# Modulated block with mLSTM heads, S5 scan and gated convolutional FFN

A Trainium2 kernel in Tile, and a series of changes to it. Each change is traced through the code, then its result is given.

The kernel normalises 512 tokens of width 1024, modulates them with columns computed from `c`, and feeds the result to an input projection, four mLSTM heads, a chunked S5 scan, a gated mix and a convolutional FFN. Most large products are split into high and low F32R parts and summed by three matmuls in `mm3`. Eight calls of `kstep` accumulate the first six projection blocks in the banks `acc0`, and the token list `SEQ` then interleaves further projections with the generator streams for S5 and for the heads. Tiles made by `tl` belong to a tag with a fixed number of slots (`BUFS` or a `bufs` argument), in SBUF or in the eight PSUM banks `acc`, `s5` and `hd`. The scheduler derives waits from the recorded reads and writes of each tile, so data order follows the code while ready work may move.

## The inputs

The reference program's inputs, by name, type and shape:

~~~text
x: float32 [1, 512, 1024]
c: float32 [1, 1024]
w_ada: float32 [1, 1024, 6144]
b_ada: float32 [1, 6144]
w_in: float32 [1, 1024, 4616]
b_in: float32 [1, 4616]
w_mlstm_conv: float32 [1, 4, 1024]
b_mlstm_conv: float32 [1, 1024]
w_mlstm_q: float32 [1, 4, 256, 128]
w_mlstm_k: float32 [1, 4, 256, 128]
mlstm_norm_gain: float32 [1, 1024]
w_mlstm_down: float32 [1, 1024, 1024]
s5_lam_re: float32 [1, 32, 64]
s5_lam_im: float32 [1, 32, 64]
s5_log_dt: float32 [1, 32]
s5_b_re: float32 [1, 32, 64, 16]
s5_b_im: float32 [1, 32, 64, 16]
s5_c_re: float32 [1, 32, 16, 64]
s5_c_im: float32 [1, 32, 16, 64]
s5_d: float32 [1, 512]
w_s5_glu: float32 [1, 512, 2048]
w_mix_out: float32 [1, 1024, 1024]
ln1_gain: float32 [1, 1024]
ln1_bias: float32 [1, 1024]
w_ffn_up: float32 [1, 1024, 5632]
w_ffn_conv: float32 [1, 3, 2816]
b_ffn_conv: float32 [1, 2816]
w_ffn_down: float32 [1, 2816, 1024]
ln2_gain: float32 [1, 1024]
ln2_bias: float32 [1, 1024]
~~~

## The kernel

This version passes the check below. Parts that the changes do not touch are left out, as marked.

~~~python
import math
from contextlib import ExitStack
import numpy as np
import concourse.bass as bass
import concourse.tile as tile
from concourse import mybir
F32 = mybir.dt.float32
F32R = mybir.dt.float32r
I32 = mybir.dt.int32
AF = mybir.ActivationFunctionType
ALU = mybir.AluOpType
PSUM = bass.MemoryType.PSUM
P = 128
S = 512
D = 1024
KD = 8
NT = 4
H = 4
QK = 128
VD = 256
VX = 258
G5 = 32
C5 = 16
N5 = 64
T5 = 8
K5 = 64
NG = 16
FH = 2816
NF = 22
NXM0 = 6
EPS = 1e-5
ALPHA = 2.0 ** 0.25
GELU_C = math.sqrt(2.0 / math.pi)
GELU_S = math.sqrt(0.044715)
BIG = 12582912.0
COLS = {}
def _col(name, n):
    COLS[name] = (sum(v[1] for v in COLS.values()), n)
for _n, _k in (("c", 8), ("ada1", 16), ("b_in", 36), ("b_gate", 8), ("cw", 32), ("cb", 8), ("gain", 8), ("d", 4),
               ("ada2", 16), ("fw", 66), ("fb", 22),
               ("mask", 16), ("selg", 8)):
    _col(_n, _k)
NCOLS = sum(v[1] for v in COLS.values())
def pack(i):
    f = np.float32
    a = {k: np.asarray(v) for k, v in i.items()}
    o = {}
    o["x"] = a["x"][0]
    wa = a["w_ada"][0].reshape(KD, P, 6, KD, P)
    o["wa1"] = wa[:, :, [1, 0]].transpose(3, 1, 0, 2, 4).reshape(KD, P, KD * 2 * P)
    o["wa2"] = wa[:, :, [4, 3, 2, 5]].reshape(KD, P, 4 * D)
    perm = np.arange(S).reshape(4, KD, C5).transpose(0, 2, 1).reshape(-1)
    w_in = a["w_in"][0]
    b_in = a["b_in"][0]
    o_i = 2 * D
    o_us = o_i + 8
    o_ga = o_us + S
    gg = np.arange(2 * D).reshape(2, KD, P).transpose(1, 0, 2).reshape(-1) + o_ga
    order = np.concatenate([o_us + perm, np.arange(o_i), gg])
    wt = w_in[:, order].reshape(KD, P, 36, P)
    bmain = b_in[order]
    o["w0"] = wt[:, :, :NXM0].reshape(KD, P, NXM0 * P)
    o["win"] = wt[:, :, NXM0:].transpose(2, 1, 0, 3).reshape(36 - NXM0, P, D)
    wg = np.zeros((KD, P, 32), f)
    wg[:, :, :8] = w_in[:, o_i:o_us].reshape(KD, P, 8)
    o["wg"] = wg.transpose(1, 0, 2).reshape(P, KD * 32)
    wq = a["w_mlstm_q"][0].reshape(2, 2, 2, P, QK)
    wk = a["w_mlstm_k"][0].reshape(2, 2, 2, P, QK)
    o["wqk"] = np.stack([wq, wk], 2).transpose(0, 4, 1, 2, 3, 5).reshape(2, P, D)
    o["wdn"] = a["w_mlstm_down"][0].reshape(KD, P, KD, P).transpose(2, 1, 0, 3).reshape(KD, P, D)
    o["wglu"] = a["w_s5_glu"][0][perm].reshape(4, P, 2, KD, P).transpose(3, 1, 2, 0, 4).reshape(KD, P, D)
    o["wmix"] = a["w_mix_out"][0].reshape(KD, P, D)
    o["wup"] = a["w_ffn_up"][0].reshape(KD, P, 2, NF, P).transpose(3, 2, 1, 0, 4).reshape(2 * NF, P, D)
    o["wfd"] = a["w_ffn_down"][0].reshape(NF, P, D)
    cols = np.zeros((P, NCOLS), f)
    def put(name, v):
        s, n = COLS[name]
        cols[:, s:s + n] = v
    ada = a["b_ada"][0].reshape(6, KD, P)
    put("c", a["c"][0].reshape(KD, P).T)
    put("ada1", ada[[1, 0]].transpose(2, 0, 1).reshape(P, 16))
    put("ada2", ada[[4, 3]].transpose(2, 0, 1).reshape(P, 16))
    put("b_in", bmain.reshape(36, P).T)
    put("b_gate", np.broadcast_to(b_in[o_i:o_us], (P, 8)))
    put("cw", a["w_mlstm_conv"][0].reshape(4, KD, P).transpose(2, 0, 1).reshape(P, 32))
    put("cb", a["b_mlstm_conv"][0].reshape(KD, P).T)
    put("gain", a["mlstm_norm_gain"][0].reshape(KD, P).T)
    put("d", a["s5_d"][0][perm].reshape(4, P).T)
    put("fw", a["w_ffn_conv"][0].reshape(3, NF, P).transpose(2, 0, 1).reshape(P, 66))
    put("fb", a["b_ffn_conv"][0].reshape(NF, P).T)
    o["rows"] = np.stack([ada[2].reshape(-1), ada[5].reshape(-1), a["ln1_gain"][0], a["ln1_bias"][0],
                          a["ln2_gain"][0], a["ln2_bias"][0]])
    lam = np.zeros((P, 3, NG), f)
    lam[:, 0] = a["s5_lam_re"][0].reshape(NG, P).T
    lam[:, 1] = a["s5_lam_im"][0].reshape(NG, P).T
    lam[:, 2] = np.repeat(a["s5_log_dt"][0].reshape(NG, 2).T, N5, 0)
    o["lam"] = lam.reshape(P, 3 * NG)
    bc = np.stack([np.stack([a["s5_b_re"][0], a["s5_b_im"][0]]),
                   np.stack([a["s5_c_re"][0], a["s5_c_im"][0]]).transpose(0, 1, 3, 2)])
    o["s5bc"] = bc.reshape(2, 2, 4, 4, P, C5).transpose(4, 2, 0, 1, 3, 5).reshape(P, 4, 256)
    o["ident"] = np.eye(P, dtype=f)
    mk = np.zeros((P, 16), f)
    mk[np.arange(16), np.arange(16)] = 1.0
    mk[32 + np.arange(16), np.arange(16)] = 1.0
    put("mask", mk)
    sg = np.zeros((P, 8), f)
    for j in range(8):
        sg[j::32, j] = 1.0
    put("selg", sg)
    o["cols"] = cols
    sh = np.zeros((P, T5, P), f)
    for t in range(T5):
        for s in range(t + 1):
            for q in range(C5):
                sh[(t - s) * C5 + q, t, (T5 - 1 - s) * C5 + q] = 1.0
    o["shift"] = sh.reshape(P, T5 * P)
    return {k: np.ascontiguousarray(v) for k, v in o.items()}
MIXB = ("s5", "hd", "hd", "acc")
FDB = ("acc", "s5", "hd", "hd")
NS = 4
M1 = 2
M2 = 2
MKR = 6
PF = 1
G2J = 19
FJ = 21
QUICK = (1, 3)
LAST = ((0, 0, 512), (1, 0, 256), (1, 256, 512))
SEQ = """
# ... lines 130 to 134 left out
""".split()
BUFS = dict(w=2, wh=3, wl=3, hp=8, hx=17, gab=4, s5b=5, s5h=8, hb=6, hh=7, acc=2, s5=2, hd=4)
def build(tc, nc, h):
    with ExitStack() as ctx:
        _build(ctx, tc, nc, h)
def _build(ctx, tc, nc, h):
    V, A, T, GP = nc.vector, nc.scalar, nc.tensor, nc.gpsimd
    sb = ctx.enter_context(tc.tile_pool(name="sb", bufs=1))
    ps = ctx.enter_context(tc.tile_pool(name="ps", bufs=1, space=PSUM))
    uid = [0]
    def tl(tag, shape, dt=F32, bufs=None, pool=None):
        uid[0] += 1
        return (pool or sb).tile(list(shape), dt, tag=tag, name=f"{tag}_{uid[0]}", bufs=bufs or BUFS[tag])
    def const(shape, dt=F32):
        uid[0] += 1
        return sb.tile(list(shape), dt, name="k_%d" % uid[0])
    def bank(tag):
        return tl(tag, [P, 512], pool=ps)
    def acc():
        return bank("acc")
    def big(shape=(P, D), dt=F32, tag="hb"):
        return tl(tag, shape, dt)
    def hx(n=512, dt=F32, parts=P, tag="hx"):
        return tl(tag, [P, 516], dt)[:parts, :n]
    def hh(n=512, dt=F32, parts=P):
        return hx(n, dt, parts, "hh")
    def s5h(n=512, dt=F32):
        return hx(n, dt, P, "s5h")
    def dma(o, i):
        return nc.sync.dma_start(o, i)
    def ts(o, i, a, b=None, op0=ALU.mult, op1=None):
        if op1 is None:
            V.tensor_scalar(o, i, a, None, op0=op0)
        else:
            V.tensor_scalar(o, i, a, b, op0=op0, op1=op1)
    def stt(o, i0, s, i1, op0=ALU.mult, op1=ALU.add, acc=None):
        if acc is None:
            V.scalar_tensor_tensor(o, i0, s, i1, op0=op0, op1=op1)
        else:
            V.scalar_tensor_tensor(o, i0, s, i1, op0=op0, op1=op1, accum_out=acc)
    def tt(o, a, b, op=ALU.mult):
        V.tensor_tensor(o, a, b, op=op)
    def sub(o, a, b):
        V.tensor_tensor(o, a, b, op=ALU.subtract)
    def f32(ap):
        return ap.bitcast(F32)
    def wload(ap, n=D, tag="w"):
        w = big(tag=tag)
        dma(w[:, :n], ap)
        return w
    def split_into(hi, lo, x):
        A.copy(hi, x)
        sub(lo, x, f32(hi))
    def wsplit(ap, n=D, tags=("wh", "wl"), w=None):
        w = wload(ap, n) if w is None else w
        wh, wl = (big(dt=F32R, tag=t) for t in tags)
        split_into(wh[:, :n], wl[:, :n], w[:, :n])
        return wh, wl
    def new_pair(tag):
        if tag in ("hx", "hh", "s5h"):
            return tl(tag, [P, 516], F32R)[:, :512], tl(tag, [P, 516], F32R)[:, :512]
        t = big((P, 2, 512), F32R, tag)
        return t[:, 0, :], t[:, 1, :]
    def pair_of(x, tag):
        p = new_pair(tag)
        split_into(p[0], p[1], x)
        return p
    def mm3(o, wh, wl, xh, xl, first, last):
        T.matmul(o, lhsT=wh, rhs=xh, start=first, stop=False)
        T.matmul(o, lhsT=wh, rhs=xl, start=False, stop=False)
        T.matmul(o, lhsT=wl, rhs=xh, start=False, stop=last)
    cols = const([P, NCOLS])
    dma(cols, h["cols"])
    xt = []
    for t in range(NT):
        xt.append(wload(h["x"][t * P:(t + 1) * P, :], tag="gab"))
    def wa_load(j):
        return [wload(h["wa1"][j, :, i * D:(i + 1) * D], tag="hb") for i in range(2)]
    def w0_load(j):
        return wload(h["w0"][j], NXM0 * P)
    was = wa_load(0)
    w0 = w0_load(0)
    ident = const([P, P])
    dma(ident, h["ident"])
    lam = const([P, 3, NG])
    dma(lam.rearrange("p a b -> p (a b)"), h["lam"])
    wgt = hx(256)
    dma(wgt, h["wg"])
    def col(name, j=0, n=1, parts=P):
        s = COLS[name][0] + j
        return cols[:parts, s:s + n]
    nhalf = const([P, 4])
    GP.memset(nhalf, -0.5)
    onec = const([P, 2])
    GP.memset(onec[:, 0:1], 1.0)
    GP.memset(onec[:, 1:2], 0.0)
    def rstd_of(out, var, n):
        GP.tensor_scalar(out, var, EPS, None, op0=ALU.add)
        GP.tensor_tensor(out, out, nhalf[:, :n], op=ALU.pow)
    def stats(x):
        mv = tl("mv", [P, 2], bufs=4)
        st = tl("st", [P, 2, 6], bufs=4)
        for n in range(2):
            V.bn_stats(st[:, n, :], x[n])
        V.bn_aggr(mv, st.rearrange("p a b -> p (a b)"))
        rs = tl("rs", [P, 1], bufs=4)
        rstd_of(rs, mv[:, 1:2], 1)
        return mv[:, 0:1], rs
    th = const([P, 8])
    A.activation(th, col("c", 0, 8), AF.Tanh, scale=0.5)
    ca = const([P, 8])
    stt(ca, th, 1.0, col("c", 0, 8), ALU.add, ALU.mult)
    ts(ca, ca, 0.5)
    crep = hx(256).rearrange("p (a b) -> p a b", a=8)
    V.tensor_copy(crep, ca[:, :, None].to_broadcast([P, 8, 32]))
    bhalf = const([P, 36])
    ts(bhalf, col("b_in", 0, 36), 0.5)
    for x in xt:
        mu, rs = stats([x[:, :512], x[:, 512:]])
        nb = tl("nb", [P, 1], bufs=4)
        stt(nb, mu, -1.0, rs, ALU.mult, ALU.mult)
        A.activation(x, x, AF.Identity, bias=nb, scale=rs)
    sc1, sh1 = const([P, 8]), const([P, 8])
    def ada1_mm(j, wa):
        pa = bank("s5")
        for kc in range(KD):
            q = kc % 4
            w = wa[kc // 4]
            T.matmul(pa[32 * q:32 * q + 32, 0:256], lhsT=crep[:, kc, :], rhs=w[:, 256 * q:256 * q + 256],
                     start=kc < 4, stop=kc >= 4)
        pc = hh(256)
        A.copy(pc, pa[:, 0:256])
        return pa, pc
    def ada1_cols(j, pa, pc):
        for i in range(2):
            T.transpose(pa[:, 256 + i * P:256 + (i + 1) * P], pc[:, i * P:(i + 1) * P], ident)
        r = tl("adr", [P, 2], bufs=2)
        V.reduce_sum(r, pa[:, 256:512].rearrange("p (i g e) -> p i g e", i=2, g=4)[:, :, :, 0], axis=mybir.AxisListType.X)
        stt(sc1[:, j:j + 1], r[:, 0:1], 1.0, col("ada1", j), ALU.add, ALU.add)
        tt(sh1[:, j:j + 1], r[:, 1:2], col("ada1", 8 + j), ALU.add)
    hj, hp = [], []
    def htr(j):
        pt = bank("s5")
        for t in range(NT):
            T.transpose(pt[:, t * P:(t + 1) * P], xt[t][:, j * P:(j + 1) * P], ident)
        x = hx()
        A.activation(x, pt, AF.Identity, bias=sh1[:, j:j + 1], scale=sc1[:, j:j + 1])
        hj.append(x)
        hp.append(pair_of(x, "hp"))
    def gts(o, i, a, b=None, op0=ALU.mult, op1=None):
        if op1 is None:
            GP.tensor_scalar(o, i, a, None, op0=op0)
        else:
            GP.tensor_scalar(o, i, a, b, op0=op0, op1=op1)
    def gtt(o, a, b, op=ALU.mult):
        GP.tensor_tensor(o, a, b, op=op)
    def exp_acc(o, x, n):
        a, r, q = (tl("ea%d" % i, [P, 16], bufs=1)[:, :n] for i in range(3))
        ib = tl("eai", [P, 16], I32, bufs=1)[:, :n]
        ts(a, x, 1.4426950408889634, BIG, ALU.mult, ALU.add)
        ts(a, a, -BIG, -126.0, ALU.add, ALU.max)
        ts(a, a, 127.0, None, ALU.min)
        stt(r, a, -0.693145751953125, x)
        stt(r, a, -1.42860682030941723212e-6, r)
        ts(q, r, 1.0 / 5040)
        for k in (720.0, 120.0, 24.0, 6.0, 2.0, 1.0):
            stt(q, q, 1.0 / k, r, ALU.add, ALU.mult)
        ts(ib, a, 127.0, 8388608.0, ALU.add, ALU.mult)
        stt(o, q, 1.0, ib.bitcast(F32), ALU.add, ALU.mult)
    prm = {}
    sgn = const([P, 2, NG])
    GP.memset(sgn[:, 0, :], -1.0)
    GP.memset(sgn[:, 1, :], 1.0)
    def pt16():
        return const([P, NG])
    def pc16():
        return const([P, 2, NG])
    def pair_b(x):
        return x[:, None, :].to_broadcast([P, 2, NG])
    def s5_scalars():
        lr, li = lam[:, 0, :], lam[:, 1, :]
        t16 = [pt16() for _ in range(3)]
        tc2 = pc16()
        def signed(c):
            o = pc16()
            gtt(o, pair_b(c[:, 1, :]), sgn)
            return o
        def csq(c, n):
            o = pc16()
            gtt(tc2, c[:, ::-1, :], n)
            gtt(o, c, pair_b(c[:, 0, :]))
            gtt(o, o, tc2, ALU.add)
            return o
        def unit(c):
            gtt(tc2, c, c)
            gtt(t16[0], tc2[:, 0, :], tc2[:, 1, :], ALU.add)
            gts(t16[0], t16[0], -0.5, 1.5, ALU.mult, ALU.add)
            gtt(c, c, pair_b(t16[0]))
# ... lines 333 to 413 left out
    def cmul(dst, x, cs, g4, conj, m):
        c, n = cs
        t = s5h()[:, :8 * m].rearrange("p (r a b) -> p r a b", r=2, a=4)
        n = n[:, ::-1, g4] if conj else n[:, :, g4]
        tt(t, x[:, ::-1], n[:, :, :, None].to_broadcast([P, 2, 4, m]))
        tt(dst, x, c[:, 0:1, g4][:, :, :, None].to_broadcast([P, 2, 4, m]))
        tt(dst, dst, t, ALU.add)
    shr = [None]
    def s5_params(q, out):
# ... lines 423 to 433 left out
        AB = big((P, 2, 4, P), tag="s5b")
# ... lines 435 to 443 left out
        G = big((P, 2, 4, P), tag="s5b")
# ... lines 445 to 457 left out
        K = s5h(256, F32R).rearrange("p (a b) -> p a b", a=2)
        A.copy(K[:, 0, :], pk[:, P:2 * P])
        sub(K[:, 1, :], pk[:, P:2 * P], f32(K[:, 0, :]))
        TT = big((P, 8, T5, C5), tag="s5b")
        for b in range(2):
            pq = bank("s5")
            for i in range(4):
                o = pq[:, i * P:(i + 1) * P]
                T.matmul(o, lhsT=shr[0][:, 4 * b + i, :], rhs=K[:, 0, :], start=True, stop=False)
                T.matmul(o, lhsT=shr[0][:, 4 * b + i, :], rhs=K[:, 1, :], start=False, stop=True)
            A.copy(TT[:, :, 4 * b:4 * b + 4, :], pq.rearrange("p (t g c) -> p g t c", t=4, c=C5))
        yield
        F = big((P, 2, 4, P), tag="s5b")
        cmul(F[:, :, :, :C5], ct, prm["apow"][0], g4, True, C5)
        for i, a_ in enumerate(prm["apow"]):
            n = C5 << i
            cmul(F[:, :, :, n:2 * n], F[:, :, :, :n], a_, g4, True, n)
        yield
        E = s5h().rearrange("p (r g k) -> p r g k", r=2, k=K5)
        t = s5h().rearrange("p (r g k) -> p r g k", r=2, k=K5)
        lo8, hi8 = prm["e8"]
        E5, t5 = (x.rearrange("p r g (i l) -> p r g i l", l=8) for x in (E, t))
        for ri in range(2):
            lv = [lo8[:, k, g4, None, :].to_broadcast([P, 4, 8, 8]) for k in (ri, 1 - ri)]
            hv = [hi8[:, k, g4, :, None].to_broadcast([P, 4, 8, 8]) for k in range(2)]
            tt(E5[:, ri], lv[0], hv[0])
            tt(t5[:, ri], lv[1], hv[1])
            tt(E[:, ri], E[:, ri], t[:, ri], ALU.add if ri else ALU.subtract)
        rho = s5h().rearrange("p (r g k) -> p r g k", r=2, k=K5)
        GP.tensor_copy(rho, prm["m8"][:, None, g4, None].to_broadcast([P, 2, 4, K5]))
        GP.memset(rho[:, :, :, 0:1], 0.0)
        out[q] = (TT, G, F, E, rho)
        yield
    def gelu2(o, x, alloc):
        a = alloc()
        A.activation(a, x, AF.Square, scale=GELU_S)
        stt(a, a, 1.0, x, ALU.add, ALU.mult)
        A.activation(a, a, AF.Tanh, scale=GELU_C)
        stt(o, a, 1.0, x, ALU.add, ALU.mult)
    yf32, ups = {}, {}
    XB = const([P, 2, 4, 2, K5])
    GP.memset(XB, 0.0)
    def s5_run(q, out):
        TT, G, F, E, rho = out[q]
        U = s5h().rearrange("p (g k) -> p g k", k=K5)
        u3 = ups[q].rearrange("p (s k) -> p s k", s=T5)
        for s in range(T5):
            r = T5 - 1 - s
            dma(U[r * C5:(r + 1) * C5], u3[:, s, :])
        yield
        vv = s5h().rearrange("p (r g k) -> p r g k", r=2, k=K5)
        for ri in range(2):
            pv = bank("s5")
            for pr in range(4):
                T.matmul(pv[:, pr * P:(pr + 1) * P], lhsT=G[:, ri, pr, :], rhs=U[:, 2 * pr:2 * pr + 2, :].rearrange("p g k -> p (g k)"),
                         start=True, stop=True)
            for g2 in range(2):
                hf = slice(64 * g2, 64 * g2 + 64)
                A.copy(vv[hf, ri], pv[hf, :].rearrange("p (a g k) -> p a g k", g=2, k=K5)[:, :, g2, :])
        pv = vv.rearrange("p r g k -> p r (g k)")
        w, t0 = (s5h().rearrange("p (r n) -> p r n", r=2) for _ in range(2))
        Ef = E.rearrange("p r g k -> p r (g k)")
        e0, e1 = (Ef[:, i:i + 1, :].to_broadcast([P, 2, 256]) for i in range(2))
        tt(w, pv, e0)
        tt(t0, pv[:, ::-1, :], e1)
        tt(w[:, 0], w[:, 0], t0[:, 0], ALU.add)
        sub(w[:, 1], w[:, 1], t0[:, 1])
        sx = s5h()
        V.tensor_tensor_scan(sx, rho.rearrange("p r g k -> p (r g k)"), w.rearrange("p r n -> p (r n)"), 0.0,
                             op0=ALU.mult, op1=ALU.add)
        yield
        sv = sx.rearrange("p (r n) -> p r n", r=2)
        tt(w, sv, e0)
        tt(t0, sv[:, ::-1, :], e1)
        w4, t4 = (x.rearrange("p r (g k) -> p r g k", k=K5)[:, :, :, :K5 - 1] for x in (w, t0))
        for g2 in range(2):
            hf = slice(64 * g2, 64 * g2 + 64)
            sub(XB[hf, 0, :, g2, 1:], w4[hf, 0], t4[hf, 0])
            tt(XB[hf, 1, :, g2, 1:], w4[hf, 1], t4[hf, 1], ALU.add)
        py = bank("s5")
        for pr in range(4):
            o = py[:, pr * P:(pr + 1) * P]
            for ri in range(2):
                T.matmul(o, lhsT=F[:, ri, pr, :], rhs=XB[:, ri, pr].rearrange("p g k -> p (g k)"), start=ri == 0, stop=False)
            for g2 in range(2):
                T.matmul(o[:, g2 * K5:(g2 + 1) * K5], lhsT=TT[:, 2 * pr + g2].rearrange("p t c -> p (t c)"),
                         rhs=U[:, 2 * pr + g2, :], start=False, stop=g2 == 1)
        Y = w.rearrange("p r n -> p (r n)").rearrange("p (a b k) -> p a b k", b=2, k=K5)
        A.copy(w.rearrange("p r n -> p (r n)"), py)
        yield
        yf = s5h()
        y3 = yf.rearrange("p (t k) -> p t k", t=T5)
        for t in range(T5):
            dma(y3[:, t, :], Y[t * C5:(t + 1) * C5].rearrange("p a b k -> p (a b) k"))
        stt(yf, ups[q], col("d", q), yf)
        gl = hx()
        gelu2(gl, yf, s5h)
        yf32[q] = gl
        yield
    ys = {}
    def ys_split():
        for j in range(4):
            p = new_pair("s5b")
            gp = yf32[j].rearrange("p (s k) -> p k s", s=T5)
            hv, lv = (x.rearrange("p (k s) -> p k s", s=T5) for x in p)
            split_into(hv, lv, gp)
            ys[j] = p
    gate = {}
    def gates():
        pg = bank("hd")
        for kc in range(KD):
            q = 32 * (kc % 4)
            T.matmul(pg[q:q + 32, :], lhsT=wgt[:, 32 * kc:32 * kc + 32], rhs=hj[kc], start=kc < 4, stop=kc >= 4)
        gr = hh()
        A.copy(gr, pg)
        pgt = bank("hd")
        for t in range(NT):
            T.matmul(pgt[:, t * 8:(t + 1) * 8], lhsT=gr[:, t * P:(t + 1) * P], rhs=col("selg", 0, 8), start=True, stop=True)
        gt = const([P, NT, 8])
        V.tensor_tensor(gt, pgt[:, :32].rearrange("p (t e) -> p t e", t=NT),
           col("b_gate", 0, 8)[:, None, :].to_broadcast([P, NT, 8]), op=ALU.add)
        fg, na, ex, z, dn, lf = (const([P, 16]) for _ in range(6))
        V.tensor_copy(fg.rearrange("p (t e) -> p t e", t=NT), gt[:, :, 4:8])
        stt(na, fg, -1.0, fg, ALU.mult, ALU.min)
        exp_acc(ex, na, 16)
        ts(dn, ex, 2.0, None, ALU.add)
        V.reciprocal(dn, dn)
        tt(ex, ex, dn)
        tt(z, ex, ex)
        ts(lf, z, 1.0 / 15)
        for n in (13, 11, 9, 7, 5, 3):
# ... lines 589 to 592 left out
        yield
        rep = hh(192).rearrange("p (a t e) -> p a t e", a=3, t=NT)
        lft = lf.rearrange("p (t e) -> p t e", t=NT)
        GP.memset(rep[:, 0], 0.0)
        rv4 = rep.rearrange("p a t (j e) -> p a t j e", e=4)
        for t in range(NT):
            GP.tensor_copy(rv4[:, 0, t, :t + 1], lft[:, t, None, :].to_broadcast([P, t + 1, 4]))
            GP.tensor_copy(rv4[:, 1, t], lft[:, t, None, :].to_broadcast([P, 4, 4]))
            GP.tensor_copy(rv4[:, 2, t], gt[:, t, None, 0:4].to_broadcast([P, 4, 4]))
        rows = []
        for a in range(3):
            pr_ = bank("hd")
            for t in range(NT):
                T.transpose(pr_[0:16, t * P:(t + 1) * P], rep[:, a, t, :], ident)
            r_ = hh(parts=16)
            A.copy(r_, pr_[0:16, :])
            rows.append(r_)
        zer = hh(parts=48)
        GP.memset(zer, 0.0)
        C16, M16 = hh(parts=16), hh(parts=16)
        V.tensor_tensor_scan(C16, rows[0], zer[0:16, :], 0.0, op0=ALU.add, op1=ALU.add)
        V.tensor_tensor_scan(M16, rows[1], rows[2], 0.0, op0=ALU.add, op1=ALU.max)
        sub(rows[0], C16, M16)
        Ahl = hx(512, F32R, 48)
        A.copy(Ahl, zer)
        A.copy(Ahl[0:16, :], rows[0])
        sub(Ahl[32:48, :], rows[0], f32(Ahl[0:16, :]))
        pcm = bank("hd")
        pcv = pcm[:, :P].rearrange("p (a t e) -> p a t e", a=2, t=NT)
        for t in range(NT):
            T.transpose(pcv[:, 0, t, :], C16[:, t * P:(t + 1) * P], ident[0:16, 0:16])
            T.transpose(pcv[:, 1, t, :], M16[:, t * P:(t + 1) * P], ident[0:16, 0:16])
        ebias = const([P, NT, 4])
        for t in range(NT):
            sub(ebias[:, t, :], gt[:, t, 0:4], pcv[:, 0, t, 4 * t:4 * t + 4])
        mneg = const([P, 16])
        V.tensor_scalar(mneg.rearrange("p (t e) -> p t e", t=NT), pcv[:, 1, :, 0:4], -1.0, None, op0=ALU.mult)
        expm = const([P, NT, 4])
        exp_acc(expm.rearrange("p t e -> p (t e)"), mneg, 16)
        gate.update(A=Ahl, ebias=ebias, expm=expm)
        yield
    prm_out = {}
    def s5_stream():
        yield from s5_scalars()
        for q in range(4):
            yield from s5_params(q, prm_out)
            yield from s5_run(q, prm_out)
        ys_split()
    side = s5_stream()
    acc0 = [acc() for _ in range(2)] + [bank("hd") for _ in range(4)]
    ada1_cols(0, *ada1_mm(0, was))
    htr(0)
    nxt = [was, w0]
    def kstep(j):
        wc = nxt[1]
        if j < KD - 1:
            nxt[:] = wa_load(j + 1), w0_load(j + 1)
        w0h, w0l = wsplit(None, NXM0 * P, w=wc)
        if j < KD - 1:
            pend = ada1_mm(j + 1, nxt[0])
        for m in range(NXM0):
            if j < KD - 1 and m == M1:
                ada1_cols(j + 1, *pend)
            if j < KD - 1 and m == M2:
                htr(j + 1)
            sl = slice(m * P, (m + 1) * P)
            mm3(acc0[m], w0h[:, sl], w0l[:, sl], hp[j][0], hp[j][1], j == 0, j == KD - 1)
    todo, ready = [], []
    for tok in SEQ:
        a = [int(v) for v in tok[1:]]
        if tok[0] in "xo":
            m = {"x": 4, "o": 12}[tok[0]] + a[0]
            if m >= NXM0:
                todo.append(h["win"][m - NXM0])
        elif tok[0] == "g":
            todo.append(h["win"][20 + 2 * a[0] + a[1] - NXM0])
        elif tok[0] in "ld":
            todo.append(h[{"l": "wglu", "d": "wdn"}[tok[0]]][a[0]])
    def ahead():
        while todo and len(ready) <= PF:
            ready.append(wsplit(todo.pop(0)))
        return ready.pop(0)
    def proj(m):
        if m < NXM0:
            return acc0[m]
        wh, wl = ahead()
        o = acc()
        for k in range(KD):
            sl = slice(k * P, (k + 1) * P)
            mm3(o, wh[:, sl], wl[:, sl], hp[k][0], hp[k][1], k == 0, k == KD - 1)
        return o
    def usplit(j):
        up = hx()
        A.activation(up.rearrange("p (s k) -> p k s", s=T5), proj(j).rearrange("p (k s) -> p k s", s=T5), AF.Identity,
                     bias=col("b_in", j))
        ups[j] = up
    xm = {}
    def xm_tile(j):
        x = hx(515)
        GP.memset(x[:, 0:3], 0.0)
        A.activation(x[:, 3:515], proj(4 + j), AF.Identity, bias=col("b_in", 4 + j))
        xm[j] = x
    gto = {}
    def om_tile(j):
        a = hx()
        A.activation(a, proj(12 + j), AF.Tanh, bias=bhalf[:, 12 + j:13 + j], scale=0.5)
        GP.tensor_scalar(a, a, 1.0, col("gain", j), op0=ALU.add, op1=ALU.mult)
        gto[j] = a
    gab = {}
    def gab_tile(j, i):
        if i == 0:
            gab[j] = big((P, 2, 512), tag="gab")
        m = 20 + 2 * j + i
        A.activation(gab[j][:, i], proj(m), AF.Tanh, bias=bhalf[:, m:m + 1], scale=0.5)
    scale4 = QK ** -0.5 / 4
    hmg = []
    def head(hd):
        u, hl = hd // 2, hd % 2
        xc = []
        for e in range(2):
            j = 2 * hd + e
            x, a, b = xm[j], hh(), hh()
            A.activation(a, x[:, 3:515], AF.Identity, bias=col("cb", j), scale=col("cw", 24 + j))
            for q in range(3):
                stt(a, x[:, q:q + 512], col("cw", 8 * q + j), a)
            A.activation(b, a, AF.Tanh, scale=0.5)
            stt(a, b, 1.0, a, ALU.add, ALU.mult)
            xc.append(pair_of(a, "hb"))
            yield
        vh, vl = ([hh(2 * VX, F32R).rearrange("p (a b) -> p a b", a=2) for _ in range(2)] for _ in range(2))
        for i in range(2):
            pv = bank("hd")
            for t in range(2):
                for e in range(2):
                    tb = slice(3 + (2 * i + t) * P, 3 + (2 * i + t + 1) * P)
                    T.transpose(pv[:, (2 * t + e) * P:(2 * t + e + 1) * P], xm[2 * hd + e][:, tb], ident)
            pvv = pv.rearrange("p (a b) -> p a b", a=2)
            A.copy(vh[i][:, :, :VD], pvv)
            sub(vl[i][:, :, :VD], pvv, f32(vh[i][:, :, :VD]))
            GP.tensor_copy(vh[i][:, :, VD:], onec[:, None, :].to_broadcast([P, 2, 2]))
            GP.tensor_copy(vl[i][:, :, VD:], onec[:, None, 1:2].to_broadcast([P, 2, 2]))
            yield
        w = hh()
        dma(w, h["wqk"][u, :, hl * 512:(hl + 1) * 512])
        wh, wl = pair_of(w, "hb")
        qk = []
        for a in range(2):
            o = bank("hd")
            for k in range(2):
                sl = slice((a * 2 + k) * P, (a * 2 + k + 1) * P)
                mm3(o, wh[:, sl], wl[:, sl], xc[k][0], xc[k][1], k == 0, k == 1)
            p = new_pair("hb")
            A.copy(p[0], o)
            sub(p[1], o, f32(p[0]))
            qk.append(p)
        q, k = qk
        yield
        p13 = big((P, 2, 512), F32R)
        Pt = [big((P, 2, 512), F32R), p13[:, :, :384], big((P, 2, 512), F32R), p13[:, :, 384:]]
        for J in range(NT):
            n = 512 - P * J
            s_ = bank("hd")[:, :n]
            kb = slice(J * P, (J + 1) * P)
            mm3(s_, k[0][:, kb], k[1][:, kb], q[0][:, J * P:], q[1][:, J * P:], True, True)
            mA = hh(n, F32R, 48)
            A.activation(mA, f32(gate["A"])[:, J * P:], AF.Copy, scale=col("mask", 4 * J + hd, parts=48))
            ab = bank("hd")[:, :n]
            T.matmul(ab, lhsT=onesr[0:48, :], rhs=mA, start=True, stop=True)
            w = hh(n)
            A.activation(w, ab, AF.Exp, bias=gate["ebias"][:, J, hd:hd + 1])
            GP.affine_select(w[:, :P], w[:, :P], pattern=[[1, P]], compare_op=ALU.is_ge, fill=0.0, base=0,
                             channel_multiplier=-1)
            stt(w, s_, scale4, w, ALU.mult, ALU.mult)
            p = Pt[J]
            split_into(p[:, 0, :n], p[:, 1, :n], w)
            yield
        hn = [hh(), hh()]
        hv = [hn[t // 2][:, (t % 2) * VD:(t % 2 + 1) * VD] for t in range(NT)]
        mv = tl("mmv", [P, NT, 2], bufs=2)
        dn = tl("mdn", [P, NT], bufs=2)
        for t in range(NT):
            o = bank("hd")[:, :VX]
            for J in range(t + 1):
                sl = slice((t - J) * P, (t - J + 1) * P)
                mm3(o, Pt[J][:, 0, sl], Pt[J][:, 1, sl], vh[J // 2][:, J % 2, :], vl[J // 2][:, J % 2, :], J == 0, J == t)
            st = tl("mst", [P, 6], bufs=4)
            V.bn_stats(st, o[:, :VD])
            V.bn_aggr(mv[:, t, :], st)
            V.tensor_copy(dn[:, t:t + 1], o[:, VD:VD + 1])
            A.activation(hv[t], o[:, :VD], AF.Identity)
            if t % 2:
                yield
        rr = tl("mrr", [P, NT], bufs=2)
        s2 = tl("ms2", [P, NT], bufs=2)
        stt(rr, dn, -1.0, dn, ALU.mult, ALU.max)
        tt(rr, rr, gate["expm"][:, :, hd], ALU.max)
        V.reciprocal(rr, rr)
        tt(s2, rr, rr)
        tt(s2, s2, mv[:, :, 1])
        rstd_of(s2, s2, 4)
        tt(s2, s2, rr)
# ... lines 794 to 809 left out
    def heads():
        for hd in range(4):
            yield from head(hd)
    def head_stream():
        yield from gates()
        yield from heads()
# ... lines 816 to 832 left out
    def row(i):
        r = [hh(), hh()]
        for n in range(2):
            dma(r[n], h["rows"][i:i + 1, n * 512:(n + 1) * 512].to_broadcast([P, 512]))
        return r
    def row_w(i):
        r = big(tag="w")
        dma(r, h["rows"][i:i + 1, :].to_broadcast([P, D]))
        return [r[:, :512], r[:, 512:]]
    def grow(i, factor):
        g = row(i)
        for n in range(2):
            o = bank("s5")
            for e, x in enumerate(pair_of(acc2[2 + i][n], "hh")):
                T.matmul(o, lhsT=onesr, rhs=x, start=e == 0, stop=e == 1)
            stt(g[n], o, 1.0, g[n], ALU.add, ALU.add)
            ts(g[n], g[n], factor)
        return g
    yp, g1 = [], []
    def glu_tile(j):
        wh, wl = ahead()
        pvl, pgt = bank("hd"), bank("hd")
        for i, o in ((1, pgt), (0, pvl)):
            for k in range(4):
                sl = slice((4 * i + k) * P, (4 * i + k + 1) * P)
                mm3(o, wh[:, sl], wl[:, sl], ys[k][0], ys[k][1], k == 0, k == 3)
        b = hh()
        A.activation(b, pgt, AF.Tanh, scale=0.25)
        stt(b, b, 1.0, pvl, ALU.add, ALU.mult)
        stt(gab[j][:, 1], gab[j][:, 1], 1.0, b, ALU.add, ALU.mult)
    def down_tile(j):
        wh, wl = ahead()
        pa = acc()
        for k in range(KD):
            sl = slice(k * P, (k + 1) * P)
            mm3(pa, wh[:, sl], wl[:, sl], hmg[k][0], hmg[k][1], k == 0, k == KD - 1)
        a = hh()
        stt(a, gab[j][:, 0], 1.0, pa, ALU.add, ALU.mult)
        stt(a, gab[j][:, 1], 0.5, a)
        yp.append(pair_of(a, "hb" if j < 5 else "s5b" if j < 7 else "s5h"))
    def g1_row():
        g1.extend(grow(0, 0.25))
    sc2, sh2 = const([P, 8]), const([P, 8])
    def ada2_cols():
# ... lines 877 to 887 left out
        ts(sc2, sc2, math.sqrt(D))
    def scaled(src, g, st, tags=("wh", "wl")):
        w = wload(src)
        wh, wl = (big(dt=F32R, tag=t) for t in tags)
        for n in range(2):
            sl = slice(n * 512, (n + 1) * 512)
            x = w[:, sl] if st is None else tl(st, [P, 516])[:, :512]
            tt(x, w[:, sl], g[n])
            split_into(wh[:, sl], wl[:, sl], x)
        return wh, wl
    wm = []
    def mix_weight():
        wm.append(scaled(h["wmix"][len(wm)], g1, None))
    ops = dict(k=kstep, u=usplit, x=xm_tile, o=om_tile, g=gab_tile, l=glu_tile, d=down_tile, A=ada2_step, R=g1_row, F=ada2_cols, M=mix_weight,
               S=lambda: next(side, None), H=lambda: next(side2, None))
    for tok in SEQ:
        ops[tok[0]](*(int(v) for v in tok[1:]))
    def mean_of(sums):
        m = tl("mom", [P, 1], bufs=8)
        V.tensor_scalar(m, sums[:, 0:1], sums[:, 1:2], -1.0 / D, op0=ALU.add, op1=ALU.mult)
        return m
    def inv_of(x, m, scratch):
        v = tl("mov", [P, 3], bufs=8)
        for n in range(2):
            A.activation(scratch[n], x[n], AF.Square, bias=m, accum_out=v[:, n:n + 1])
        GP.tensor_scalar(v[:, 2:3], v[:, 0:1], v[:, 1:2], EPS * D, op0=ALU.add, op1=ALU.add)
        rs = tl("rs", [P, 1], bufs=4)
        GP.tensor_tensor(rs, v[:, 2:3], nhalf[:, :1], op=ALU.pow)
        return rs
    def parts(t):
        return LAST if t == NT - 1 else ((0, 0, 512), (1, 0, 512))
    def quick(xs):
# ... lines 920 to 923 left out
        def add(i):
            V.bn_stats(st[:, i, :], xs[i])
        def close():
            V.bn_aggr(mv, st[:, :len(xs), :].rearrange("p a b -> p (a b)"))
            GP.tensor_scalar(rs, mv[:, 1:2], EPS, float(D), op0=ALU.add, op1=ALU.mult)
            GP.tensor_tensor(rs, rs, nhalf[:, :1], op=ALU.pow)
            ts(nm, mv[:, 0:1], -1.0)
            return nm, rs
        return add, close
    def post(t, bk, gain, bias, res, alloc, sums=None):
        r, o = ([alloc(), alloc()] for _ in range(2))
        if t not in QUICK:
# ... lines 936 to 960 left out
    def rstd_row(i):
        g = row(i)
        for n in range(2):
            ts(g[n], g[n], math.sqrt(D))
        return g
    l1g, l1b = rstd_row(2), row(3)
    def tail_product(acts, src, g, st, nk, kr, tags, finish, order, first=(), hook=None):
        bk = [[bank(t_), bank(t_)] for t_ in order]
        def one(k, t, n, wh, wl, c_=slice(0, 512)):
            sl = slice(n * 512 + c_.start, n * 512 + c_.stop)
            tk = slice(t * P, (t + 1) * P)
            mm3(bk[t][n][:, c_], acts[k][0][:, tk], acts[k][1][:, tk], wh[:, sl], wl[:, sl], k == 0, k == nk - 1 and c_.stop == 512)
        last = []
        def resident():
            i = len(last)
            last.append(scaled(src[nk - kr + i], g, st, tags[i]))
# ... lines 977 to 1043 left out
    tail_product(yp, h["wmix"], g1, "hx", KD, MKR, ([("hp", "hp")] * 4 + [("gab", "gab")] * 2)[:MKR], finish1, MIXB, first=wm, hook=lambda: h2tr(0))
    def up_mm(o, w, c_):
        for k in range(KD):
            sl = slice(k * P, (k + 1) * P)
            mm3(o[:, c_], w[0][:, sl], w[1][:, sl], h2[k][0][:, c_], h2[k][1][:, c_], k == 0, k == KD - 1)
    gp_ = []
    def gate_half(j, og):
        gb_ = hh(514)
        GP.memset(gb_[:, 0:2], 0.0)
        A.copy(gb_[:, 2:514], og)
        a = hh()
        A.activation(a, og, AF.Identity, bias=col("fb", j), scale=col("fw", 44 + j))
        for q in range(2):
            stt(a, gb_[:, q:q + 512], col("fw", 22 * q + j), a)
        gg = hh()
        gelu2(gg, a, hh)
        return gg
    def val_half(j, gg, ov):
        tt(gg, ov, gg)
        gp_.append(pair_of(gg, "hp" if j < 8 else "hb" if j < 13 else "s5b" if j < 15 else "hx" if j < 18 else "gab"))
# ... lines 1064 to 1095 left out
    def finish2(t, bk):
        if not l2:
            l2.extend((row_w(4), row_w(5)))
            for n in range(2):
                ts(l2[0][n], l2[0][n], math.sqrt(D))
        r = yield from post(t, bk, l2[0], l2[1], x1[t], hh)
        for n in range(2):
            dma(h["out"][t * P:(t + 1) * P, n * 512:(n + 1) * 512], r[n])
        yield
    tail_product(gp_, h["wfd"], g2, "hh", NF, 8, [("s5b", "s5b")] * 2 + [("hp", "hp")] * 4 + [("hb", "hb")] * 2, finish2, FDB, first)
def kernel(**inputs):
# ... lines 1107 to 1111 left out
    for n, v in packed.items():
        arrays["in_" + n] = v
        h[n] = nc.dram_tensor("in_" + n, v.shape, mybir.dt.from_np(v.dtype), kind="ExternalInput").ap()
    h["out"] = nc.dram_tensor("out_0", (S, D), F32, kind="ExternalOutput").ap()
# ... lines 1116 to 1120 left out
~~~

## The check

Each version is built for the chip and then run in the instruction-level simulator with its race detector on. The run must end, and the outputs must be finite and agree with the reference within bounds. A version can fail by a data race (a PSUM bank conflict among them), a semaphore race, a deadlock, NaN or inf, wrong values, a read of memory that it has not written, or a refusal by the build. The simulator fills memory that was never written with NaN and refuses most reads of bytes that still belong to an earlier tile. Tile gives a tile its slot at its first write; tiles of one tag take their slots in the order in which the code first writes them, while other ready work may be reordered; a deadlock over slots is found when the kernel is built.

## Change 1, to the kernel above

This one passes the check and is taken as given; a later change starts from it.

~~~diff
--- before.py
+++ after.py
@@ -99,10 +99,6 @@
                    np.stack([a["s5_c_re"][0], a["s5_c_im"][0]]).transpose(0, 1, 3, 2)])
     o["s5bc"] = bc.reshape(2, 2, 4, 4, P, C5).transpose(4, 2, 0, 1, 3, 5).reshape(P, 4, 256)
     o["ident"] = np.eye(P, dtype=f)
-    mk = np.zeros((P, 16), f)
-    mk[np.arange(16), np.arange(16)] = 1.0
-    mk[32 + np.arange(16), np.arange(16)] = 1.0
-    put("mask", mk)
     sg = np.zeros((P, 8), f)
     for j in range(8):
         sg[j::32, j] = 1.0
@@ -141,6 +137,7 @@
     V, A, T, GP = nc.vector, nc.scalar, nc.tensor, nc.gpsimd
     sb = ctx.enter_context(tc.tile_pool(name="sb", bufs=1))
     ps = ctx.enter_context(tc.tile_pool(name="ps", bufs=1, space=PSUM))
+    dp = ctx.enter_context(tc.tile_pool(name="dp", bufs=1, space=bass.MemoryType.DRAM))
     uid = [0]
     def tl(tag, shape, dt=F32, bufs=None, pool=None):
         uid[0] += 1
@@ -563,6 +560,7 @@
             split_into(hv, lv, gp)
             ys[j] = p
     gate = {}
+    drow = dp.tile([16, 512], F32, name="drow")
     def gates():
         pg = bank("hd")
         for kc in range(KD):
@@ -607,16 +605,13 @@
             r_ = hh(parts=16)
             A.copy(r_, pr_[0:16, :])
             rows.append(r_)
-        zer = hh(parts=48)
+        zer = hh(parts=16)
         GP.memset(zer, 0.0)
         C16, M16 = hh(parts=16), hh(parts=16)
-        V.tensor_tensor_scan(C16, rows[0], zer[0:16, :], 0.0, op0=ALU.add, op1=ALU.add)
+        V.tensor_tensor_scan(C16, rows[0], zer, 0.0, op0=ALU.add, op1=ALU.add)
         V.tensor_tensor_scan(M16, rows[1], rows[2], 0.0, op0=ALU.add, op1=ALU.max)
         sub(rows[0], C16, M16)
-        Ahl = hx(512, F32R, 48)
-        A.copy(Ahl, zer)
-        A.copy(Ahl[0:16, :], rows[0])
-        sub(Ahl[32:48, :], rows[0], f32(Ahl[0:16, :]))
+        dma(drow, rows[0])
         pcm = bank("hd")
         pcv = pcm[:, :P].rearrange("p (a t e) -> p a t e", a=2, t=NT)
         for t in range(NT):
@@ -629,7 +624,7 @@
         V.tensor_scalar(mneg.rearrange("p (t e) -> p t e", t=NT), pcv[:, 1, :, 0:4], -1.0, None, op0=ALU.mult)
         expm = const([P, NT, 4])
         exp_acc(expm.rearrange("p t e -> p (t e)"), mneg, 16)
-        gate.update(A=Ahl, ebias=ebias, expm=expm)
+        gate.update(ebias=ebias, expm=expm)
         yield
     prm_out = {}
     def s5_stream():
@@ -704,6 +699,10 @@
             gab[j] = big((P, 2, 512), tag="gab")
         m = 20 + 2 * j + i
         A.activation(gab[j][:, i], proj(m), AF.Tanh, bias=bhalf[:, m:m + 1], scale=0.5)
+    def decay_rows(hd, J):
+        w = hh(512 - P * J)
+        dma(w, drow[4 * J + hd:4 * J + hd + 1, P * J:].to_broadcast([P, 512 - P * J]))
+        return w
     scale4 = QK ** -0.5 / 4
     hmg = []
     def head(hd):
@@ -746,6 +745,7 @@
             sub(p[1], o, f32(p[0]))
             qk.append(p)
         q, k = qk
+        decay = [decay_rows(hd, 0)]
         yield
         p13 = big((P, 2, 512), F32R)
         Pt = [big((P, 2, 512), F32R), p13[:, :, :384], big((P, 2, 512), F32R), p13[:, :, 384:]]
@@ -754,12 +754,10 @@
             s_ = bank("hd")[:, :n]
             kb = slice(J * P, (J + 1) * P)
             mm3(s_, k[0][:, kb], k[1][:, kb], q[0][:, J * P:], q[1][:, J * P:], True, True)
-            mA = hh(n, F32R, 48)
-            A.activation(mA, f32(gate["A"])[:, J * P:], AF.Copy, scale=col("mask", 4 * J + hd, parts=48))
-            ab = bank("hd")[:, :n]
-            T.matmul(ab, lhsT=onesr[0:48, :], rhs=mA, start=True, stop=True)
-            w = hh(n)
-            A.activation(w, ab, AF.Exp, bias=gate["ebias"][:, J, hd:hd + 1])
+            if J < NT - 1:
+                decay.append(decay_rows(hd, J + 1))
+            w = decay.pop(0)
+            A.activation(w, w, AF.Exp, bias=gate["ebias"][:, J, hd:hd + 1])
             GP.affine_select(w[:, :P], w[:, :P], pattern=[[1, P]], compare_op=ALU.is_ge, fill=0.0, base=0,
                              channel_multiplier=-1)
             stt(w, s_, scale4, w, ALU.mult, ALU.mult)
~~~

## Change 2, on top of change 1

This one passes the check and is taken as given; a later change starts from it.

~~~diff
--- before.py
+++ after.py
@@ -38,7 +38,7 @@
     COLS[name] = (sum(v[1] for v in COLS.values()), n)
 for _n, _k in (("c", 8), ("ada1", 16), ("b_in", 36), ("b_gate", 8), ("cw", 32), ("cb", 8), ("gain", 8), ("d", 4),
                ("ada2", 16), ("fw", 66), ("fb", 22),
-               ("mask", 16), ("selg", 8)):
+               ("selg", 8)):
     _col(_n, _k)
 NCOLS = sum(v[1] for v in COLS.values())
 def pack(i):
~~~

## Change 3, to the kernel above

~~~diff
--- before.py
+++ after.py
@@ -47,7 +47,8 @@
     o = {}
     o["x"] = a["x"][0]
     wa = a["w_ada"][0].reshape(KD, P, 6, KD, P)
-    o["wa1"] = wa[:, :, [1, 0]].transpose(3, 1, 0, 2, 4).reshape(KD, P, KD * 2 * P)
+    o["wa1"] = wa[:, :, [1, 0]].transpose(3, 4, 2, 0, 1).reshape(KD, P, 2 * D)
+    o["c"] = a["c"].reshape(1, D)
     o["wa2"] = wa[:, :, [4, 3, 2, 5]].reshape(KD, P, 4 * D)
     perm = np.arange(S).reshape(4, KD, C5).transpose(0, 2, 1).reshape(-1)
     w_in = a["w_in"][0]
@@ -205,6 +206,11 @@
         T.matmul(o, lhsT=wl, rhs=xh, start=False, stop=last)
     cols = const([P, NCOLS])
     dma(cols, h["cols"])
+    XB = const([P, 2, 4, 2, K5])
+    CA = XB.rearrange("p r a g k -> p (r a g k)")
+    dma(CA, h["c"].to_broadcast([P, D]))
+    ident = const([P, P])
+    dma(ident, h["ident"])
     xt = []
     for t in range(NT):
         xt.append(wload(h["x"][t * P:(t + 1) * P, :], tag="gab"))
@@ -214,8 +220,6 @@
         return wload(h["w0"][j], NXM0 * P)
     was = wa_load(0)
     w0 = w0_load(0)
-    ident = const([P, P])
-    dma(ident, h["ident"])
     lam = const([P, 3, NG])
     dma(lam.rearrange("p a b -> p (a b)"), h["lam"])
     wgt = hx(256)
@@ -240,47 +244,54 @@
         rs = tl("rs", [P, 1], bufs=4)
         rstd_of(rs, mv[:, 1:2], 1)
         return mv[:, 0:1], rs
+    tw = big(tag="hb")
+    A.activation(tw, CA, AF.Tanh, scale=0.5)
+    stt(CA, tw, 1.0, CA, ALU.add, ALU.mult)
     th = const([P, 8])
     A.activation(th, col("c", 0, 8), AF.Tanh, scale=0.5)
     ca = const([P, 8])
     stt(ca, th, 1.0, col("c", 0, 8), ALU.add, ALU.mult)
     ts(ca, ca, 0.5)
-    crep = hx(256).rearrange("p (a b) -> p a b", a=8)
-    V.tensor_copy(crep, ca[:, :, None].to_broadcast([P, 8, 32]))
     bhalf = const([P, 36])
     ts(bhalf, col("b_in", 0, 36), 0.5)
-    for x in xt:
+    norm = []
+    def x_norm(t, a, b):
+        nb, rs = norm[t]
+        x = xt[t][:, a:b]
+        tc.keep_in_program_order(A.activation(x, x, AF.Identity, bias=nb, scale=rs))
+    for t, x in enumerate(xt):
         mu, rs = stats([x[:, :512], x[:, 512:]])
         nb = tl("nb", [P, 1], bufs=4)
         stt(nb, mu, -1.0, rs, ALU.mult, ALU.mult)
-        A.activation(x, x, AF.Identity, bias=nb, scale=rs)
+        norm.append((nb, rs))
+        x_norm(t, 0, D if t < 2 else P)
+    wz = const([P, 512], mybir.dt.bfloat16)
+    GP.memset(wz, 0.0)
+    def warm(o, n):
+        for _ in range(n):
+            i = T.matmul(o, lhsT=wz[:, :P], rhs=wz, start=True, stop=True)
+        return i
     sc1, sh1 = const([P, 8]), const([P, 8])
-    def ada1_mm(j, wa):
-        pa = bank("s5")
-        for kc in range(KD):
-            q = kc % 4
-            w = wa[kc // 4]
-            T.matmul(pa[32 * q:32 * q + 32, 0:256], lhsT=crep[:, kc, :], rhs=w[:, 256 * q:256 * q + 256],
-                     start=kc < 4, stop=kc >= 4)
-        pc = hh(256)
-        A.copy(pc, pa[:, 0:256])
-        return pa, pc
-    def ada1_cols(j, pa, pc):
+    def ada1(j, wa):
+        r = tl("adr", [P, 2], bufs=2)
         for i in range(2):
-            T.transpose(pa[:, 256 + i * P:256 + (i + 1) * P], pc[:, i * P:(i + 1) * P], ident)
-        r = tl("adr", [P, 2], bufs=2)
-        V.reduce_sum(r, pa[:, 256:512].rearrange("p (i g e) -> p i g e", i=2, g=4)[:, :, :, 0], axis=mybir.AxisListType.X)
+            stt(wa[i], wa[i], 0.5, CA, ALU.mult, ALU.mult, acc=r[:, i:i + 1])
         stt(sc1[:, j:j + 1], r[:, 0:1], 1.0, col("ada1", j), ALU.add, ALU.add)
         tt(sh1[:, j:j + 1], r[:, 1:2], col("ada1", 8 + j), ALU.add)
     hj, hp = [], []
     def htr(j):
         pt = bank("s5")
         for t in range(NT):
-            T.transpose(pt[:, t * P:(t + 1) * P], xt[t][:, j * P:(j + 1) * P], ident)
+            i = T.transpose(pt[:, t * P:(t + 1) * P], xt[t][:, j * P:(j + 1) * P], ident)
         x = hx()
-        A.activation(x, pt, AF.Identity, bias=sh1[:, j:j + 1], scale=sc1[:, j:j + 1])
+        a = A.activation(x, pt, AF.Identity, bias=sh1[:, j:j + 1], scale=sc1[:, j:j + 1])
         hj.append(x)
-        hp.append(pair_of(x, "hp"))
+        p = new_pair("hp")
+        b = A.copy(p[0], x)
+        tc.keep_in_program_order(b)
+        sub(p[1], x, f32(p[0]))
+        hp.append(p)
+        return i
     def gts(o, i, a, b=None, op0=ALU.mult, op1=None):
         if op1 is None:
             GP.tensor_scalar(o, i, a, None, op0=op0)
@@ -495,8 +506,6 @@
         A.activation(a, a, AF.Tanh, scale=GELU_C)
         stt(o, a, 1.0, x, ALU.add, ALU.mult)
     yf32, ups = {}, {}
-    XB = const([P, 2, 4, 2, K5])
-    GP.memset(XB, 0.0)
     def s5_run(q, out):
         TT, G, F, E, rho = out[q]
         U = s5h().rearrange("p (g k) -> p g k", k=K5)
@@ -640,19 +649,28 @@
         ys_split()
     side = s5_stream()
     acc0 = [acc() for _ in range(2)] + [bank("hd") for _ in range(4)]
-    ada1_cols(0, *ada1_mm(0, was))
-    htr(0)
+    wbank = acc0[0]
+    warm(wbank, 34)
+    ada1(0, was)
+    w0s = tuple(big(dt=F32R, tag=t) for t in ("wh", "wl"))
+    tc.keep_in_program_order(A.copy(w0s[0][:, :NXM0 * P], w0[:, :NXM0 * P]))
+    lasttr = htr(0)
+    sub(w0s[1][:, :NXM0 * P], w0[:, :NXM0 * P], f32(w0s[0][:, :NXM0 * P]))
+    with tc.issue_after(lasttr.ins):
+        warm(wbank, 9)
+    for t in (2, 3):
+        x_norm(t, P, D)
     nxt = [was, w0]
     def kstep(j):
         wc = nxt[1]
         if j < KD - 1:
             nxt[:] = wa_load(j + 1), w0_load(j + 1)
-        w0h, w0l = wsplit(None, NXM0 * P, w=wc)
+        w0h, w0l = w0s if j == 0 else wsplit(None, NXM0 * P, w=wc)
         if j < KD - 1:
-            pend = ada1_mm(j + 1, nxt[0])
+            ada1(j + 1, nxt[0])
+        if j == KD - 2:
+            GP.memset(XB, 0.0)
         for m in range(NXM0):
-            if j < KD - 1 and m == M1:
-                ada1_cols(j + 1, *pend)
             if j < KD - 1 and m == M2:
                 htr(j + 1)
             sl = slice(m * P, (m + 1) * P)
~~~

The change computes the first modulation columns with accumulating vector operations on a broadcast `CA` stored in `XB`, re-lays `wa1`, adds warm-up matmuls and orders some scalar work. Two things are to be checked: whether the memset of `XB` falls after the last `ada1` read of `CA` and before `s5_run` uses `XB`, and whether `accum_out` yields the sum over the re-laid `wa1` row.

`XB` has 2·4·2·64 = 1024 elements per partition, which is `D`, so `CA` covers it exactly. `ada1(0, was)` precedes the loop, and `kstep(j)` calls `ada1(j + 1, nxt[0])` for j = 0 to 6. The memset stands in `kstep(6)` after `ada1(7)`, and the tracked overlap holds it behind that read. `s5_run(0)` needs `ups[0]`, taken from `acc0[0]`, a sum closed only in `kstep(7)`. Its writes to `XB` start at column 1, so column 0 keeps the zero.

`transpose(3, 4, 2, 0, 1)` puts, in row m of block j, the 1024 input weights of output m for each i, in the order of `h["c"]`. `CA` holds `(tanh(c/2) + 1) * c`, twice silu, and the scalar 0.5 removes the two. The Trainium skill (Advanced Engine Details and Errata) gives the vector engine a per-partition accumulator for a fused reduce, so `r[:, i]` gets the row's product with silu.

Each `keep_in_program_order` call is given the instruction just traced, so as named it asks for no order but the code's own. `htr(0)` reads columns 0 to 127 of `xt[2]` and `xt[3]`, which `x_norm(t, 0, P)` has normalised before it. The warm-up matmuls write `acc0[0]` before `kstep(0)`, whose first matmul into that bank has `start=True`.

Verdict: it passes the check.

Result: the version passed the check.

## Change 4, on top of change 3

~~~diff
--- before.py
+++ after.py
@@ -244,9 +244,10 @@
         rs = tl("rs", [P, 1], bufs=4)
         rstd_of(rs, mv[:, 1:2], 1)
         return mv[:, 0:1], rs
-    tw = big(tag="hb")
-    A.activation(tw, CA, AF.Tanh, scale=0.5)
-    stt(CA, tw, 1.0, CA, ALU.add, ALU.mult)
+    for i, tw in enumerate((hx(), hh())):
+        c_ = CA[:, i * 512:(i + 1) * 512]
+        A.activation(tw, c_, AF.Tanh, scale=0.5)
+        stt(c_, tw, 1.0, c_, ALU.add, ALU.mult)
     th = const([P, 8])
     A.activation(th, col("c", 0, 8), AF.Tanh, scale=0.5)
     ca = const([P, 8])
~~~

The change replaces the single `hb` scratch tile for the `CA` tanh with one `hx` and one `hh` tile, each handling 512 columns. Two things are to be checked: whether the added first writes in `hx` and `hh` leave slots for every later tile of those tags, and whether the two halves together update every column of `CA` before `ada1` reads it.

`hx` has 17 slots. In code order its first writes are `wgt`, then the new scratch tile, then the eight `x` tiles of `htr`: ten tiles, even if none were freed. `hh` has 7 slots, and the other scratch tile is written once ahead of the later tiles of that tag. Each scratch tile is written by one Tanh and read by one `stt`. Both need only the `CA` load and no further tile of either tag, so the slots come back without waiting on anything that follows. The `hb` tag, with 6 slots, now carries one tile fewer beside the pairs from `wa_load`.

The loop takes `CA[:, 0:512]` for i = 0 and `CA[:, 512:1024]` for i = 1, which together are all `D` = 1024 columns. `hx()` and `hh()` return 512-column views, as wide as `c_`. Each half becomes `(tw + 1.0) * c_`, the formula of the single tile. `ada1(0, was)` is traced later and reads the whole of `CA`, which overlaps both writes, so the tracked dependency makes it follow both.

Verdict: it passes the check.

Result: the version passed the check.

## Change 5, on top of change 3

~~~diff
--- before.py
+++ after.py
@@ -183,13 +183,24 @@
         w = big(tag=tag)
         dma(w[:, :n], ap)
         return w
-    def split_into(hi, lo, x):
-        A.copy(hi, x)
-        sub(lo, x, f32(hi))
-    def wsplit(ap, n=D, tags=("wh", "wl"), w=None):
+    kept = {}
+    def keep(i):
+        e = i.ins.engine
+        if e in kept:
+            tc.add_manual_dep(i.ins, kept[e].name, mybir.DependencyInfo(mybir.DependencyClass.NoSync, mybir.DependencyReason.DATA),
+                              reason="order")
+        kept[e] = i.ins
+    def split_into(hi, lo, x, pin=False):
+        i = A.copy(hi, x)
+        if pin:
+            keep(i)
+        i = V.tensor_tensor(lo, x, f32(hi), op=ALU.subtract)
+        if pin:
+            keep(i)
+    def wsplit(ap, n=D, tags=("wh", "wl"), w=None, pin=False):
         w = wload(ap, n) if w is None else w
         wh, wl = (big(dt=F32R, tag=t) for t in tags)
-        split_into(wh[:, :n], wl[:, :n], w[:, :n])
+        split_into(wh[:, :n], wl[:, :n], w[:, :n], pin)
         return wh, wl
     def new_pair(tag):
         if tag in ("hx", "hh", "s5h"):
@@ -220,6 +231,8 @@
         return wload(h["w0"][j], NXM0 * P)
     was = wa_load(0)
     w0 = w0_load(0)
+    ident = const([P, P])
+    dma(ident, h["ident"])
     lam = const([P, 3, NG])
     dma(lam.rearrange("p a b -> p (a b)"), h["lam"])
     wgt = hx(256)
@@ -244,9 +257,6 @@
         rs = tl("rs", [P, 1], bufs=4)
         rstd_of(rs, mv[:, 1:2], 1)
         return mv[:, 0:1], rs
-    tw = big(tag="hb")
-    A.activation(tw, CA, AF.Tanh, scale=0.5)
-    stt(CA, tw, 1.0, CA, ALU.add, ALU.mult)
     th = const([P, 8])
     A.activation(th, col("c", 0, 8), AF.Tanh, scale=0.5)
     ca = const([P, 8])
@@ -258,11 +268,11 @@
     def x_norm(t, a, b):
         nb, rs = norm[t]
         x = xt[t][:, a:b]
-        tc.keep_in_program_order(A.activation(x, x, AF.Identity, bias=nb, scale=rs))
+        keep(A.activation(x, x, AF.Identity, bias=nb, scale=rs))
     for t, x in enumerate(xt):
         mu, rs = stats([x[:, :512], x[:, 512:]])
         nb = tl("nb", [P, 1], bufs=4)
-        stt(nb, mu, -1.0, rs, ALU.mult, ALU.mult)
+        keep(V.scalar_tensor_tensor(nb, mu, -1.0, rs, op0=ALU.mult, op1=ALU.mult))
         norm.append((nb, rs))
         x_norm(t, 0, D if t < 2 else P)
     wz = const([P, 512], mybir.dt.bfloat16)
@@ -275,9 +285,9 @@
     def ada1(j, wa):
         r = tl("adr", [P, 2], bufs=2)
         for i in range(2):
-            stt(wa[i], wa[i], 0.5, CA, ALU.mult, ALU.mult, acc=r[:, i:i + 1])
-        stt(sc1[:, j:j + 1], r[:, 0:1], 1.0, col("ada1", j), ALU.add, ALU.add)
-        tt(sh1[:, j:j + 1], r[:, 1:2], col("ada1", 8 + j), ALU.add)
+            keep(V.scalar_tensor_tensor(wa[i], wa[i], 0.5, CA, op0=ALU.mult, op1=ALU.mult, accum_out=r[:, i:i + 1]))
+        keep(V.scalar_tensor_tensor(sc1[:, j:j + 1], r[:, 0:1], 1.0, col("ada1", j), op0=ALU.add, op1=ALU.add))
+        keep(V.tensor_tensor(sh1[:, j:j + 1], r[:, 1:2], col("ada1", 8 + j), op=ALU.add))
     hj, hp = [], []
     def htr(j):
         pt = bank("s5")
@@ -285,11 +295,10 @@
             i = T.transpose(pt[:, t * P:(t + 1) * P], xt[t][:, j * P:(j + 1) * P], ident)
         x = hx()
         a = A.activation(x, pt, AF.Identity, bias=sh1[:, j:j + 1], scale=sc1[:, j:j + 1])
+        keep(a)
         hj.append(x)
         p = new_pair("hp")
-        b = A.copy(p[0], x)
-        tc.keep_in_program_order(b)
-        sub(p[1], x, f32(p[0]))
+        split_into(p[0], p[1], x, True)
         hp.append(p)
         return i
     def gts(o, i, a, b=None, op0=ALU.mult, op1=None):
@@ -652,22 +661,19 @@
     wbank = acc0[0]
     warm(wbank, 34)
     ada1(0, was)
-    w0s = tuple(big(dt=F32R, tag=t) for t in ("wh", "wl"))
-    tc.keep_in_program_order(A.copy(w0s[0][:, :NXM0 * P], w0[:, :NXM0 * P]))
+    w0s = wsplit(None, NXM0 * P, w=w0, pin=True)
     lasttr = htr(0)
-    sub(w0s[1][:, :NXM0 * P], w0[:, :NXM0 * P], f32(w0s[0][:, :NXM0 * P]))
     with tc.issue_after(lasttr.ins):
         warm(wbank, 9)
     for t in (2, 3):
         x_norm(t, P, D)
-    nxt = [was, w0]
+    w0p = [w0s]
     def kstep(j):
-        wc = nxt[1]
+        w0h, w0l = w0p.pop()
         if j < KD - 1:
-            nxt[:] = wa_load(j + 1), w0_load(j + 1)
-        w0h, w0l = w0s if j == 0 else wsplit(None, NXM0 * P, w=wc)
-        if j < KD - 1:
-            ada1(j + 1, nxt[0])
+            wa, wn = wa_load(j + 1), w0_load(j + 1)
+            ada1(j + 1, wa)
+            w0p.append(wsplit(None, NXM0 * P, w=wn, pin=True))
         if j == KD - 2:
             GP.memset(XB, 0.0)
         for m in range(NXM0):
~~~

The change adds `keep` dependency chains, splits `w0` one `kstep` ahead, adds a second `ident` allocation and load, and removes `tw` with the two operations that rewrote `CA`. Two things are to be checked: whether `CA` holds the values that the factor 0.5 in `ada1` assumes, and whether the `keep` edges are free of a cycle with the `wh` and `wl` slot waits.

`dma(CA, h["c"].to_broadcast([P, D]))` fills `CA` with raw `c`. The removed `stt(CA, tw, 1.0, CA, ALU.add, ALU.mult)` was the step that turned it into `c * (1 + tanh(c/2))`, twice silu. `ada1` still multiplies `wa[i]` by 0.5 and by `CA`, so `r` now sums weights times `c / 2` instead of weights times silu(c). For c = 2 the factor is 1 instead of 1.76, and for c = -2 it is -1 instead of -0.24. The tile `ca` still holds silu as eight columns, but `ada1` does not read it. All eight columns of `sc1` and `sh1` are wrong, and `htr` applies them to every block of the projections' input. The values stay finite, and nothing downstream restores the factor.

The `keep` edges run from a later instruction to an earlier one on the same engine, and two `wh`/`wl` pairs of three slots are live per `kstep`, so the build closes no circle. The second `ident` loads the same identity and is harmless. The output is wrong.

Verdict: it gives wrong values.

Result: the version gave wrong values.

~~~text
output 0 (1, 512, 1024): relative error 5.230e-01 (under 2e-2 is asked for); farthest at (0, 7, 813): 23.237255096435547 for -12.719826698303223
~~~

## Change 6, on top of change 2

~~~diff
--- before.py
+++ after.py
@@ -605,13 +605,16 @@
             r_ = hh(parts=16)
             A.copy(r_, pr_[0:16, :])
             rows.append(r_)
-        zer = hh(parts=16)
+        zer = hh(parts=48)
         GP.memset(zer, 0.0)
         C16, M16 = hh(parts=16), hh(parts=16)
-        V.tensor_tensor_scan(C16, rows[0], zer, 0.0, op0=ALU.add, op1=ALU.add)
+        V.tensor_tensor_scan(C16, rows[0], zer[0:16, :], 0.0, op0=ALU.add, op1=ALU.add)
         V.tensor_tensor_scan(M16, rows[1], rows[2], 0.0, op0=ALU.add, op1=ALU.max)
         sub(rows[0], C16, M16)
-        dma(drow, rows[0])
+        Ahl = hx(512, F32R, 48)
+        A.copy(Ahl, zer)
+        A.copy(Ahl[0:16, :], rows[0])
+        sub(Ahl[32:48, :], rows[0], f32(Ahl[0:16, :]))
         pcm = bank("hd")
         pcv = pcm[:, :P].rearrange("p (a t e) -> p a t e", a=2, t=NT)
         for t in range(NT):
~~~

The change replaces the DMA of `rows[0]` into `drow` with code that builds a 48-partition split tile `Ahl`, and widens `zer` to 48 partitions. Two things are to be checked: whether `drow` is written before `decay_rows` reads it, and whether the `hx` slot that `Ahl` takes is released in time for later `hx` tiles.

`dma(drow, rows[0])` filled the DRAM tile once the decay rows were formed by `sub(rows[0], C16, M16)`. The diff removes it, and the printed code from that `sub` to the end of `gates` sends nothing to `drow`; the elided lines of `gates` come before `rows` exists. The rows go into `Ahl` instead, while `gate.update(ebias=ebias, expm=expm)` still passes no `Ahl` on. `head(0)` then runs `decay = [decay_rows(hd, 0)]`, whose DMA broadcasts `drow[0:1, 0:]` over 128 partitions. With no writer there is nothing for it to wait for, and it reads memory that the simulator filled with NaN. That load is the first place to meet NaN, ahead of the `AF.Exp`. No code fills `drow` on a chip either, so the harm is real too.

`Ahl` takes one of 17 `hx` slots. Its accesses are two copies and one subtraction in `gates`, after which it is released, so later `hx` tiles are not held up. The 48-row `zer` only feeds the scan and the copy. The fault is the unwritten `drow`.

Verdict: it produces NaN or inf.

Result: the version produced NaN or inf.

~~~text
NonfiniteError: drow_150 has 65536 nan elements, 100%
~~~
